# A change to a kernel

A Trainium2 kernel in raw Bass. Each change is traced through the code before it is run; then its result is given, and at the end why.

## The inputs

From the reference program:

~~~python
D_MODEL = 1024
BATCH = 1
SEQ = 256
DEPTH = 1
DEC_BATCH = 8
DEC_SEQ = 16
PAST_LEN = 256
CHUNK = 64
META = 16
HEAD_DIM = 64
MIX_WIDTH = D_MODEL
FOX_WIDTH = MIX_WIDTH // 2
FOX_HEADS = FOX_WIDTH // HEAD_DIM
DIFF_WIDTH = MIX_WIDTH - FOX_WIDTH
DIFF_HEADS = DIFF_WIDTH // (2 * HEAD_DIM)
N_IN = 3 * FOX_WIDTH + FOX_HEADS + 3 * DIFF_WIDTH
SPLITS = [int(i) for i in np.cumsum([FOX_WIDTH, FOX_WIDTH, FOX_WIDTH, FOX_HEADS, DIFF_WIDTH, DIFF_WIDTH, DIFF_WIDTH])[:-1]]
ROPE_THETA = 10000.0
Q_BLOCK = 128
N_EXPERTS = 32
TOP_K = 4
D_FF = D_MODEL
SWIGLU_LIMIT = 7.0
SWIGLU_ALPHA = 1.702
MOE_BLOCK = 128
RMS_EPS = 1e-6
FORGET_BIAS_INIT = 3.0
GAIN_NOISE = 0.01
LAMBDA_STD = 0.1
ROUTER_BIAS_STD = 0.01
BIAS_STD = 0.01
kernel_name = 'fox_diff_hybrid_stream_step'
F32 = jnp.float32
_drawn_inputs = setup_inputs
def setup_inputs(seed: int = 0) -> dict:
    key = jax.random.key(seed)
    ks = iter(jax.random.split(key, 32))
    def normal(shape, scale=1.0):
        return scale * jax.random.normal(next(ks), shape, F32)
    def gain(shape):
        return 1.0 + GAIN_NOISE * normal(shape)
    return {
        'x_prompt': normal((BATCH, SEQ, D_MODEL)),
        'x_sample': normal((DEC_BATCH, DEC_SEQ, D_MODEL)),
        'cache_fox_k': normal((DEPTH, DEC_BATCH, PAST_LEN, FOX_HEADS, HEAD_DIM)),
        'cache_fox_v': normal((DEPTH, DEC_BATCH, PAST_LEN, FOX_HEADS, HEAD_DIM)),
        'cache_fox_logf': jax.nn.log_sigmoid(FORGET_BIAS_INIT + normal((DEPTH, DEC_BATCH, PAST_LEN, FOX_HEADS))),
        'cache_diff_k': normal((DEPTH, DEC_BATCH, PAST_LEN, DIFF_HEADS, 2 * HEAD_DIM)),
        'cache_diff_v': normal((DEPTH, DEC_BATCH, PAST_LEN, DIFF_HEADS, 2 * HEAD_DIM)),
        'meta_tokens': normal((META, D_MODEL)),
        'attn_norm': gain((DEPTH, D_MODEL)),
        'w_in': normal((DEPTH, D_MODEL, N_IN), D_MODEL ** -0.5),
        'b_forget': FORGET_BIAS_INIT + normal((DEPTH, FOX_HEADS), 0.1),
        'fox_q_norm': gain((DEPTH, HEAD_DIM)),
        'fox_k_norm': gain((DEPTH, HEAD_DIM)),
        'diff_q_norm': gain((DEPTH, HEAD_DIM)),
        'diff_k_norm': gain((DEPTH, HEAD_DIM)),
        'lambda_q1': normal((DEPTH, HEAD_DIM), LAMBDA_STD),
        'lambda_k1': normal((DEPTH, HEAD_DIM), LAMBDA_STD),
        'lambda_q2': normal((DEPTH, HEAD_DIM), LAMBDA_STD),
        'lambda_k2': normal((DEPTH, HEAD_DIM), LAMBDA_STD),
        'diff_out_norm': gain((DEPTH, 2 * HEAD_DIM)),
        'w_out': normal((DEPTH, MIX_WIDTH, D_MODEL), MIX_WIDTH ** -0.5),
        'ffn_norm': gain((DEPTH, D_MODEL)),
        'w_router': normal((DEPTH, D_MODEL, N_EXPERTS), D_MODEL ** -0.5),
        'b_router': normal((DEPTH, N_EXPERTS), ROUTER_BIAS_STD),
        'w_gate_up': normal((DEPTH, N_EXPERTS, D_MODEL, 2 * D_FF), D_MODEL ** -0.5),
        'b_gate_up': normal((DEPTH, N_EXPERTS, 2 * D_FF), BIAS_STD),
        'w_down': normal((DEPTH, N_EXPERTS, D_FF, D_MODEL), D_FF ** -0.5),
        'b_down': normal((DEPTH, N_EXPERTS, D_MODEL), BIAS_STD),
    }
def setup_inputs(seed=0):
    import zlib
    import numpy as np
    out = dict(_drawn_inputs(seed))
    spreads = {}
    factors = {'fox_q_norm': 8.0,
     'fox_k_norm': 5.135,
     'diff_k_norm': 3.351,
     'b_gate_up': 8.0,
     'b_down': 8.0}
    for name, (base, spread) in spreads.items():
        noise = np.random.default_rng([zlib.crc32(name.encode()), seed]).standard_normal(out[name].shape)
        drawn = base * np.exp(spread * noise) if base else spread * noise
        out[name] = __import__('jax').numpy.asarray(drawn.astype(out[name].dtype))
    for name, factor in factors.items():
        out[name] = (out[name] * factor).astype(out[name].dtype)
    return out
~~~

## The kernel

This version passes the check below. Parts that the changes do not touch are left out, as marked.

~~~python
import concourse.bass as bass
from concourse import mybir
from contextlib import ExitStack
F32 = mybir.dt.float32
I32 = mybir.dt.int32
U32 = mybir.dt.uint32
ACT = mybir.ActivationFunctionType
ALU = mybir.AluOpType
AX = mybir.AxisListType
D = 1024
META, SEQ, BATCH_D, NEW, PAST = 16, 256, 8, 16, 256
HD = 64
# ... lines 13 to 15 left out
P = 128
KC = D // P
# ... lines 18 to 20 left out
TILES = [(0, META), (META, P), (META + P, P), (META + 2 * P, P)]
NTOK = META + SEQ + P
NKEY_P = META + SEQ
# ... lines 24 to 26 left out
CHUNKS_OVER = 3 * P // SLOTS - 1
PIECES = 12
RING = 8
SLOT_W = 2048
PIECE_W = 4096
# ... lines 32 to 37 stand in the diff
def constants():
    import numpy as np
    c = {}
    i = np.arange(P)
    c["ident"] = np.eye(P)
# ... lines 43 to 47 left out
    before = ((i[:, None] < i[None, :]) * 1.0).astype(np.float32)
# ... lines 49 to 60 left out
    out = np.concatenate([c[n] for n, _ in CONSTS], axis=1).astype(np.float32)
# ... lines 62 to 72 left out
def build(nc, io, out):
    ctx = ExitStack()
    with ctx:
        arena_t = ctx.enter_context(nc.sbuf_tensor("arena", [P, 53200], F32))
        arena = arena_t[:, :]
        psum = ctx.enter_context(nc.psum_tensor("psum", [P, 8 * 512], F32))
        banks = [psum[:, 512 * i:512 * (i + 1)] for i in range(8)]
        def sem(name):
            return ctx.enter_context(nc.semaphore(name))
        def at(off, n):
            return arena[:, off:off + n]
# ... lines 84 to 110 left out
        stat = at(take(48), 48)
        xeps = stat[:, 36:40]
        nc0 = take(NKEY_P)
        hnT = at3(take(8 * NTOK), 8, NTOK)
# ... lines 115 to 138 left out
        gains = at3(t0 + 3072, 4, HD)
# ... lines 140 to 143 left out
        junk = at(t0, 1024)
        xs = [at(14 * SLOT_W + 1024 * t, 1024) for t in range(4)]
        cache = [at((12 + 2 * i) * SLOT_W, 4096).rearrange("p (s t n) -> p s t n", s=4, t=2) for i in range(2)]
        nc_p = at(nc0, NKEY_P)
# ... lines 148 to 152 left out
        y = at3(a0, 3, D)
        x2n = at3(a0 + 3072, 3, D)
# ... lines 155 to 161 left out
        rows = at(a0 + 12288, D)
# ... lines 163 to 178 left out
        own_e = [at(nc0 + 128 * i, P) for i in range(2)]
        before, places = C["causal"], C["chunk"][:, 0:SLOTS]
        ovf = at(hn0 + 2928, 80)
        ovo = at(hn0 + 3008, 80)
        ovm = at(hn0 + 3088, 16)
        junk2 = act
# ... lines 185 to 190 stand in the diff
        s_vec, o_turned, o_copied, h_done = sem("s_vec"), sem("o_turned"), sem("o_copied"), sem("h_done")
        actT_done, actT_a, actT_v, down_done, rows_a, rows_v = [sem(n) for n in
            ("actT_done", "actT_a", "actT_v", "down_done", "rows_a", "rows_v")]
        s_x = [sem(f"s_x{t}") for t in range(4)]
        s_win = [sem(f"s_win{b}") for b in range(6)]
        s_wout = sem("s_wout")
        ring_in = [sem(f"ring_in{i}") for i in range(RING)]
        s_ck, s_cv = [sem("s_ck0"), sem("s_ck1")], [sem("s_cv0"), sem("s_cv1")]
        s_v3 = [sem("s_v3_0"), sem("s_v3_1")]
        s_lfc, s_lfn, s_lfout = sem("s_lfc"), sem("s_lfn"), sem("s_lfout")
        s_store = [sem("s_store0"), sem("s_store1")]
        s_vout = sem("s_vout")
        s_xr, s_wrt, s_bdn, s_bgu = sem("s_xr"), sem("s_wrt"), sem("s_bdn"), sem("s_bgu")
        s_bef = sem("s_bef")
        bias_done, bias_kept, chunk_kept = sem("bias_done"), sem("bias_kept"), sem("chunk_kept")
        gates_ready, selg_ready, h_rc = sem("gates_ready"), sem("selg_ready"), sem("h_rc")
        cum_done, ncs_ready, s_spread, spread = sem("cum_done"), sem("ncs_ready"), sem("s_spread"), sem("spread")
        s_yout = sem("s_yout")
        v_step, a_step, g_step = sem("v_step"), sem("a_step"), sem("g_step")
        sq_done, ms_done, rt_done, xn_done = sem("sq_done"), sem("ms_done"), sem("rt_done"), sem("xn_done")
        vec_T, gcol_done, xT_done, hnT_a, hnT_v = sem("vec_T"), sem("gcol_done"), sem("xT_done"), sem("hnT_a"), sem("hnT_v")
        z_done, z_sq, z_ms, z_rt, z_read, z_out, z_copied = [sem(n) for n in
            ("z_done", "z_sq", "z_ms", "z_rt", "z_read", "z_out", "z_copied")]
        z_scaled, z_T, zT_copied, ff_done = sem("z_scaled"), sem("z_T"), sem("zT_copied"), sem("ff_done")
        gain_ready, zero_ready, meta_v = sem("gain_ready"), sem("zero_ready"), sem("meta_v")
        lg_v, lg_a, lf_ready, lam_v, lam_a, comb_ready = [sem(n) for n in
            ("lg_v", "lg_a", "lf_ready", "lam_v", "lam_a", "comb_ready")]
        kc_T, kc_v, kc_a, kc_g = sem("kc_T"), sem("kc_v"), sem("kc_a"), sem("kc_g")
        scored, maxed, exped, normed, turned, turn_copied, mixed, mix_copied = [sem(n) for n in
            ("scored", "maxed", "exped", "normed", "turned", "turn_copied", "mixed", "mix_copied")]
        o_sq, o_ms, o_rt = sem("o_sq"), sem("o_ms"), sem("o_rt")
        o_done, y_added, h_sq, h_ms, h_rt, h_n = [sem(n) for n in ("o_done", "y_added", "h_sq", "h_ms", "h_rt", "h_n")]
        h_T, hT_a, hT_v, logit_done, top_done, gate_done, route_done = [sem(n) for n in
            ("h_T", "hT_a", "hT_v", "logit_done", "top_done", "gate_done", "route_done")]
        rank_done, table_done, first_table, p_first = [sem(n) for n in ("rank_done", "table_done", "first_table", "p_first")]
        last_sel, own_ready, places_ready = [sem(n) for n in ("last_sel", "own_ready", "places_ready")]
        sel_ready, selT_done, selT_copied, xg_done, xg_a, xg_v, piece_done = [sem(n) for n in
            ("sel_ready", "selT_done", "selT_copied", "xg_done", "xg_a", "xg_v", "piece_done")]
        glu_ready, sig_ready, act_ready, scat_done = [sem(n) for n in
            ("glu_ready", "sig_ready", "act_ready", "scat_done")]
        e_step, p_step = sem("e_step"), sem("p_step")
        BLOCKS = [(512, "k", 0), (1024, "v", 0), (2056, "k", 1), (0, "q", 0), (1544, "q", 1), (2568, "v", 1)]
        META_BLOCKS = [0, 1, 2, 5]
        units = [(bi, kind, g, t) for bi, (_, kind, g) in enumerate(BLOCKS[:5]) for t in (1, 2, 3)]
# ... lines 235 to 240 left out
        def rows_of(u):
            bi, _, _, t = units[u]
# ... lines 243 to 264 left out
        def last_of(bi):
            return max(i for i, x in enumerate(units) if x[0] == bi) + 1
# ... lines 267 to 277 left out
        rows_no = {i: n for n, i in enumerate(i for i in range(NA) if by_rows(i))}
        rms_no = {i: n for n, i in enumerate(i for i in range(NA) if att[i]["g"] == 1)}
        copies = [j for i in range(NA + 3) for j in (i - 3, i - 1) if 0 <= j < NA and by_rows(j) == (j == i - 3)]
        copy_no = {j: n + 1 for n, j in enumerate(copies)}
# ... lines 282 to 300 left out
        def piece_src(pair, r):
            e = pair * 2 + r % 2
            name, i = ("w_gate_up", r // 2) if r < 8 else ("w_down", (r - 8) // 2)
            rows_ = io[name][0, bass.ds(e, 1)].rearrange("a (p q) n -> p (a q n)", p=P)
# ... lines 305 to 332 left out
        def _(sp):
            sp.dma_start(ident, io["consts"][:, 0:P]).then_inc(s_ident, 16)
            for t in range(2):
                sp.dma_start(xs[1 + t], io["x_prompt"][0, P * t:P * (t + 1), :]).then_inc(s_x[1 + t], 16)
            def load_w_in(bi):
                c0 = BLOCKS[bi][0]
                sp.dma_start(slot(2 * bi, 2).rearrange("p (k n) -> p k n", k=8),
                             io["w_in"][0, :, c0:c0 + W].rearrange("(k p) n -> p k n", p=P)).then_inc(s_win[bi], 16)
            def load_first(k0, arrived):
                c0 = BLOCKS[0][0]
                sp.dma_start(slot(k0 // 4).rearrange("p (k n) -> p k n", k=4),
# ... lines 344 to 354 stand in the diff
                sp.dma_start(w_ff[:, :, 0:8], io["w_in"][0, :, 1536:1544].rearrange("(k p) n -> p k n", p=P)
                             ).then_inc(s_wff, 16)
            sp.dma_start(b_ff, io["b_forget"][0].partition_broadcast(P)).then_inc(s_bff, 16)
            for i, name in enumerate(("lambda_q1", "lambda_k1", "lambda_q2", "lambda_k2")):
                sp.dma_start(lamv[:, i], io[name][0].partition_broadcast(P)).then_inc(s_small, 16)
            sp.dma_start(rot.rearrange("p t c h -> p (t c h)"), io["rot"][:, :]).then_inc(s_rot, 16)
            load_w_in(2)
            sp.dma_start(gcol_x, io["ffn_norm"][0].rearrange("(p k) -> p k", p=P)).then_inc(s_gx, 16)
            sp.dma_start(b_rt, io["b_router"][0].partition_broadcast(P)).then_inc(s_small, 16)
            def load_cache(b, kv):
                i = b % 2
                for g, name in enumerate(("cache_fox_", "cache_diff_")):
                    sp.dma_start(cache[i][:, 2 * g + "kv".index(kv)],
                                 io[name + kv][0, b].rearrange("(t p) h d -> p t (h d)", p=P)
                                 ).then_inc((s_ck if kv == "k" else s_cv)[i], 16)
            def load_v3(b):
                for g, name in enumerate(("fox_v_s", "diff_v_s")):
                    sp.dma_start(v3[b % 2][META:META + NEW, g], out[name][0, b].rearrange("i h d -> i (h d)")
                                 ).then_inc(s_v3[b % 2], 16)
            for u, (bi, kind, g, t) in enumerate(units):
                r0, n = TILES[t]
                name = ("fox_", "diff_")[g] + kind
                if kind != "q":
                    dst = (out[name + "_p"][0, 0, r0:r0 + n].rearrange("r h d -> r (h d)") if t < 3 else
# ... lines 379 to 389 left out
                if u == 7:
                    for t_ in range(2):
                        sp.dma_start(lf_cache[:, t_], io["cache_fox_logf"][0, :, P * t_:P * (t_ + 1)].rearrange("b p h -> p b h")
                                     ).then_inc(s_lfc, 16)
                if u == 8:
                    load_cache(0, "k")
# ... lines 396 to 402 stand in the diff
                    sp.wait_ge(lf_ready, 1)
                    for t_ in range(3):
                        r0, n = TILES[t_]
                        sp.dma_start(out["fox_logf_p"][0, 0, r0:r0 + n], lf[0:n, t_]).then_inc(s_lfout, 16)
                    sp.dma_start(out["fox_logf_s"][0].rearrange("b i h -> (b i) h"), lf[:, 3]).then_inc(s_lfout, 16)
                    sp.wait_ge(s_lfout, 64)
                    sp.dma_start(lf_new[META:META + NEW], out["fox_logf_s"][0].rearrange("b i h -> i b h")).then_inc(s_lfn, 16)
                for bi in [b for b in range(6) if last_of(b) == u + 1]:
                    sp.wait_ge(z_done, u + 1)
                    if bi < 2:
                        for s in (2 * bi, 2 * bi + 1):
                            sp.dma_start(slot(s).rearrange("p (k n) -> p k n", k=2),
                                         io["w_out"][0, 2 * P * s:2 * P * (s + 1)].rearrange("(k p) n -> p k n", p=P)
# ... lines 416 to 425 left out
            for b in range(BATCH_D):
                sp.dma_start(TS[:, b], ncs[8 * b:8 * b + 8].unsqueeze(1).to_broadcast([8, NEW, NKEY_S])
# ... lines 428 to 436 left out
            sp.dma_start(before, io["before"][:, :]).then_inc(s_bef, 16)
            sp.wait_ge(kc_g, 2 * BATCH_D)
            for t in range(2):
                sp.dma_start(y[:, t], io["x_prompt"][0, P * t:P * (t + 1), :]).then_inc(s_xr, 16)
            sp.dma_start(y[:, 2], io["x_sample"].rearrange("b i n -> (b i) n")).then_inc(s_xr, 16)
# ... lines 442 to 446 left out
            sp.dma_start(w_rt, io["w_router"][0].rearrange("(k p) e -> p k e", p=P)).then_inc(s_wrt, 16)
# ... lines 448 to 450 left out
            for n in range(4):
                sp.dma_start(bgu4[E * n:E * (n + 1)], io["b_gate_up"][0, :, 512 * n:512 * (n + 1)]).then_inc(s_bgu, 16)
            for hf in range(2):
                sp.dma_start(bdn2[E * hf:E * (hf + 1)], io["b_down"][0, :, 512 * hf:512 * (hf + 1)]).then_inc(s_bdn, 16)
# ... lines 455 to 477 left out
            def over(p, r, at_):
                sp.wait_ge(piece_done, at_(PIECES, 0))
                for q in range(PIECES):
                    s, _, use = over_slot(q)
# ... lines 482 to 490 left out
        def _(g_):
            steps = [0]
            def link(ins):
                steps[0] += 1
                ins.then_inc(g_step, 1)
                g_.wait_ge(g_step, steps[0])
# ... lines 497 to 500 left out
            for u, (bi, kind, g, t) in enumerate(units):
# ... lines 502 to 527 left out
            def keys(s):
# ... lines 529 to 535 left out
                if s == 0:
                    new = TS[:, :, META + PAST:]
                    g_.wait_ge(s_spread, 16 * BATCH_D)
                    nc.gpsimd.tensor_tensor(new, new, C["smask"].unsqueeze(1).to_broadcast([P, BATCH_D, NEW]), ALU.add
# ... lines 540 to 555 left out
            def inverse(t):
# ... lines 557 to 561 left out
                nc.gpsimd.tensor_scalar(ms, ms, 1.0 / D, EPS, ALU.mult, ALU.add).then_inc(h_ms, 1)
# ... lines 563 to 574 left out
            def own_rows(u, pair):
                nc.gpsimd.tensor_copy(own_e[u].rearrange("p (x s) -> p x s", x=2),
                                      C["eye4"][:, bass.ds(pair * 2, 2)].unsqueeze(2).to_broadcast([P, 2, SLOTS])
# ... lines 578 to 626 left out
        def _(ac):
            steps = [0]
            def link(ins):
                steps[0] += 1
                ins.then_inc(a_step, 1)
# ... lines 632 to 640 stand in the diff
            def hn_evac(t):
# ... lines 642 to 666 stand in the diff
                    ac.wait_ge(lg_v, i)
                    nc.scalar.activation(ffl, ffl, f).then_inc(lg_a, 1)
                    if i == 1:
                        ac.wait_ge(lam_v, 1)
                        nc.scalar.activation(stat[:, 10:12], stat[:, 10:12], ACT.Exp).then_inc(lam_a, 1)
            def zT_evac(u):
                bi, kind, g, t = units[u]
                r0, n = TILES[t]
# ... lines 675 to 677 left out
                if kind == "k":
                    nc.scalar.activation(kT[g][:, :, r0:r0 + n], bank[:, :, 0:n], ACT.Copy).then_inc(zT_copied, 1)
                elif t < 3:
                    nc.scalar.activation(qT[g][:, :, P * (t - 1):P * t], bank, ACT.Copy).then_inc(zT_copied, 1)
                else:
                    for i in range(2):
                        half = slice(64 * i, 64 * i + 64)
                        last = nc.scalar.activation(qS[g][half, :, :, 16 * i:16 * i + 16],
                                                    bank[half].rearrange("p j (b i) -> p j b i", b=8), ACT.Copy)
                    last.then_inc(zT_copied, 1)
            def exps(i):
# ... lines 689 to 693 left out
                if x["where"] == "p":
                    for a in range(2):
                        last = nc.scalar.activation(probs2[i % 3][:, a, 0:x["nk"]], probs2[i % 3][:, a, 0:x["nk"]], ACT.Exp,
                                                    scale=-1.0, bias=stat[:, 12 + c + a:13 + c + a],
                                                    accum_out=stat[:, 18 + c + a:19 + c + a])
                else:
                    pr = probs[i % 3][:, 0:x["nk"]]
                    src = pr if x["g"] == 0 else banks[i % 2][:, 0:x["nk"]]
                    last = nc.scalar.activation(pr, src, ACT.Exp, scale=-1.0 if x["g"] == 0 else 1.0,
                                                bias=stat[:, 12 + c:13 + c], accum_out=stat[:, 18 + c:19 + c])
# ... lines 704 to 706 left out
            for u, (bi, kind, g, t) in enumerate(units):
# ... lines 708 to 712 left out
                if kind != "v":
# ... lines 714 to 717 left out
                    nc.scalar.activation(sq[rw], z, ACT.Square).then_inc(z_sq, 1)
                    ac.wait_ge(z_ms, m + 1)
                    nc.scalar.activation(ss8[rw, 1], ss8[rw, 0], ACT.Sqrt).then_inc(z_rt, 1)
                    late.append(u)
                else:
# ... lines 723 to 728 left out
                    nc.scalar.activation(dst, z, ACT.Copy, scale=stat[rw, t:t + 1]).then_inc(z_copied, 1)
                    if t == 0:
                        for i in range(2):
                            nc.scalar.activation(v3[i][0:META, g], z, ACT.Copy, scale=stat[rw, t:t + 1]).then_inc(meta_v, 1)
                if u == NU - 3:
                    nc.scalar.activation(stat[:, 40:41], stat[:, 8:9], ACT.Exp)
                if u == NU - 2:
# ... lines 736 to 741 stand in the diff
                    log_gates()
            while late:
                zT_evac(late.pop(0))
            def kc_evac(s):
# ... lines 746 to 751 left out
                nc.scalar.activation(kTc[s % 2][:, :, P:2 * P],
                                     kc_bank(s, 1).rearrange("p (j r) -> p j r", j=4), ACT.Copy).then_inc(kc_a, 1)
            def turn_evac(i):
# ... lines 755 to 761 left out
                if x["where"] == "p" and x["g"] == 0:
                    nc.scalar.activation(pT2[i % 2][:, :, 0:P * nf], pT_pair[:, :, 0:P * nf], ACT.Copy)
                    nc.scalar.activation(pT2[i % 2][0:nr, :, 2 * P:3 * P], pT_pair[0:nr, :, 2 * P:3 * P], ACT.Copy
# ... lines 765 to 770 left out
                nc.scalar.activation(dst[:, 0:P * nf], src[:, 0:P * nf], ACT.Copy)
                nc.scalar.activation(dst[0:nr, 2 * P:3 * P], src[0:nr, 2 * P:3 * P], ACT.Copy).then_inc(turn_copied, 1)
            def square_rows(i):
# ... lines 774 to 779 left out
                nc.scalar.activation(osq, banks[6 + i % 2][:, 0:P], ACT.Square,
                                     accum_out=stat[:, n % 2:n % 2 + 1]).then_inc(o_sq, 1)
# ... lines 782 to 796 left out
            def square(t):
                ac.wait_ge(y_added, 2 * t + 2)
                nc.scalar.activation(junk2, y[:, t], ACT.Square, accum_out=stat[:, 20 + t:21 + t]).then_inc(h_sq, 1)
            def square_half(hf):
                ac.wait_ge(y_added, 5 + hf)
                c = (22, 46)[hf]
                nc.scalar.activation(junk2[:, 0:512], y[:, 2, 512 * hf:512 * hf + 512], ACT.Square,
                                     accum_out=stat[:, c:c + 1]).then_inc(h_sq, 1)
            def scale(t):
                ac.wait_ge(h_rc, t + 1)
                nc.scalar.activation(x2n[:, t].rearrange("s (k p) -> s p k", k=8), y[:, t].rearrange("s (p k) -> s p k", k=8),
                                     ACT.Copy, scale=stat[:, 24 + t:25 + t]).then_inc(h_n, 1)
            def hT_evac(t, ks=(0, 1, 4, 5)):
# ... lines 810 to 812 left out
                for k in ks:
                    last = nc.scalar.activation(XTr[t][:, k], turned_row(k), ACT.Copy, scale=gcol[:, 8 + k:9 + k])
                last.then_inc(hT_a, 1)
            def gates(t):
                ac.wait_ge(top_done, t + 1)
                nc.scalar.activation(rt[:, 64 + 16 * t:68 + 16 * t], rt[:, 16 * t:16 * t + 4], ACT.Exp,
                                     bias=stat[:, 28 + t:29 + t], accum_out=stat[:, 32 + t:33 + t]).then_inc(gate_done, 1)
# ... lines 820 to 832 left out
            def gathered(at_, u):
                ac.wait_ge(xg_done, at_(2, 1))
                for k in range(4):
                    nc.scalar.activation(XT[u][:, k], banks[6][:, P * k:P * (k + 1)], ACT.Copy,
                                         scale=gcol_x[:, k:k + 1]).then_inc(xg_a, 1)
            def pair(at_, u, next_at=None):
# ... lines 839 to 844 left out
                nc.scalar.activation(actT[:, 0:4], banks[4].rearrange("p (c s) -> p c s", c=4), ACT.Copy).then_inc(actT_a, 1)
                ac.wait_ge(selT_done, at_(1, 1))
                nc.scalar.activation(gT, banks[3][:, 0:384], ACT.Copy).then_inc(selT_copied, 1)
                ac.wait_ge(down_done, at_(1, 1))
                nc.scalar.activation(rows[:, 0:512], banks[0], ACT.Copy).then_inc(rows_a, 1)
# ... lines 850 to 853 left out
            def over(p, r, at_):
# ... lines 855 to 857 left out
                nc.scalar.activation(stat[:, 40:41], stat[:, 20:21], ACT.Copy)
            over_blocks(ac, over)
        @block.vector
        def _(ve):
            steps = [0]
            def link(ins):
# ... lines 864 to 869 stand in the diff
            def hn_evac(t):
# ... lines 871 to 877 stand in the diff
                cols = slice(c[0], c[-1] + 1)
                ve.wait_ge(sq_done, n_)
                nc.vector.tensor_scalar(stat[:, cols], stat[:, cols], 1.0 / D, EPS, ALU.mult, ALU.add).then_inc(ms_done, 1)
                ve.wait_ge(ms_done, n_)
                link(nc.vector.tensor_scalar(xeps[:, cols], stat[:, cols], EPS, None, ALU.mult))
                ve.wait_ge(rt_done, n_)
                link(nc.vector.reciprocal(stat[:, cols], stat[:, 4 + c[0]:5 + c[-1]]))
# ... lines 885 to 891 stand in the diff
                link(nc.vector.tensor_scalar(gains[:, i], gains[:, i], HD ** -0.5, None, ALU.mult))
            def lambdas():
                ve.wait_ge(s_small, 16 * 5)
                for i in range(2):
                    link(nc.vector.tensor_tensor(lamv[:, 2 * i], lamv[:, 2 * i], lamv[:, 2 * i + 1], ALU.mult))
# ... lines 897 to 921 left out
            def gate_logs():
# ... lines 923 to 928 left out
                nc.vector.tensor_copy(lf_new[0:META], lf[0:META, 0:1].to_broadcast([META, 8, 8])).then_inc(lf_ready, 1)
# ... lines 930 to 933 left out
            def keep_bias(p):
                B = S_pair(0)
                causal = C["causal"].unsqueeze(1).to_broadcast([P, 2, P])
# ... lines 937 to 942 left out
            for u, (bi, kind, g, t) in enumerate(units):
# ... lines 944 to 955 left out
                ins = nc.vector.tensor_tensor(zn[rw].rearrange("p (h d) -> p h d", h=8), z,
                                              ss8[rw, 1].unsqueeze(2).to_broadcast([n, 8, HD]), ALU.mult)
# ... lines 958 to 968 left out
                ins = nc.vector.tensor_tensor(dst[rw].rearrange("p (h d) -> p h d", h=8),
                                              zn[rw].rearrange("p (h d) -> p h d", h=8),
                                              gains[rw, gi:gi + 1].to_broadcast([n, 8, HD]), ALU.mult)
                if g == 0:
                    ins.then_inc(z_out, 1)
                    ve.wait_ge(z_out, m + 1)
                    nc.vector.tensor_copy(stat[:, 9:10], stat[:, 8:9]).then_inc(z_scaled, 1)
                else:
                    ins.then_inc(z_scaled, 1)
# ... lines 978 to 986 stand in the diff
                    gate_logs()
                    lambda_maps()
                if m == 3:
                    gate_sums()
# ... lines 991 to 1003 left out
            def maxes(i):
# ... lines 1005 to 1007 left out
                if x["where"] == "p":
# ... lines 1009 to 1012 left out
                    for a in range(2):
                        last = nc.vector.tensor_tensor_reduce(
                            out=probs2[i % 3][:, a, 0:x["nk"]], in0=S_pair(i)[:, a, 0:x["nk"]], in1=masked(x, a),
                            scale=-1.0, scalar=3.0e38, op0=ALU.add, op1=ALU.min, accum_out=stat[:, c + a:c + a + 1])
# ... lines 1017 to 1022 left out
                if x["g"] == 0:
                    ve.wait_ge(spread, 1)
                    ve.wait_ge(turned, i - 2)
                    nc.vector.tensor_tensor_reduce(out=probs[i % 3][:, 0:x["nk"]], in0=src, in1=TS[:, x["b"]], scale=-1.0,
                                                   scalar=3.0e38, op0=ALU.add, op1=ALU.min, accum_out=out_
# ... lines 1028 to 1119 left out
            def route(t):
# ... lines 1121 to 1131 left out
                link(nc.vector.tensor_tensor(EQ[t], C["iota"][:, 0:E].unsqueeze(2).to_broadcast([P, E, TOPK]),
                                             ix[:, 0:TOPK].unsqueeze(1).to_broadcast([P, E, TOPK]), ALU.is_equal))
                nc.vector.tensor_reduce(M[:, t], EQ[t], AX.X, ALU.add).then_inc(route_done, 1)
            def gate(t):
# ... lines 1136 to 1139 left out
                link(nc.vector.tensor_tensor(EG, EQ[t], g4.unsqueeze(1).to_broadcast([P, E, TOPK]), ALU.mult))
# ... lines 1141 to 1231 left out
                gathered(at_, 0)
                ve.wait_ge(s_yout, at_(48, 64 - 48 * PAIRS))
                pair(at_, 0)
            over_blocks(ve, over)
# ... lines 1236 to 1253 stand in the diff
                pe.wait_ge(s_wff, 16)
                for k in range(8):
                    j = k % 4
                    last = mm(banks[6][32 * j:32 * j + 32, 0:NTOK], w_ff[:, k], hnT[:, k], start=(k < 4), stop=(k >= 4))
                last.then_inc(ff_done, 1)
            def gate_rows():
                pe.wait_ge(ff_copied, 1)
                pe.wait_ge(s_const, 16)
                for t_ in range(4):
                    r0, n = TILES[t_]
                    last = mm(banks[6][0:n, 448 + 8 * t_:456 + 8 * t_], ffc[:, r0:r0 + n], C["pick"], start=True, stop=True)
                last.then_inc(ffn_done, 1)
            def gate_cumulate():
                pe.wait_ge(lf_ready, 1)
                R, later = banks[6][0:8], C["cumul"][:, P:P + 1]
                mm(R[:, 0:META], lf[0:META, 0], C["cumul"][0:META, 0:META], start=True, stop=False, skip_group_check=True)
                mm(R[:, META:NKEY_P], lf[0:META, 0], later[0:META].to_broadcast([META, SEQ]), start=True, stop=False,
                   skip_group_check=True)
                mm(R[:, META:META + P], lf[:, 1], C["cumul"][:, 0:P], start=False, stop=False, skip_group_check=True)
                mm(R[:, META + P:NKEY_P], lf[:, 1], later.to_broadcast([P, P]), start=False, stop=False,
                   skip_group_check=True)
                mm(R[:, META + P:NKEY_P], lf[:, 2], C["cumul"][:, 0:P], start=False, stop=True,
                   skip_group_check=True).then_inc(ncp_done, 1)
            def turn_z(u):
# ... lines 1278 to 1283 left out
                for j in range(4):
                    last = nc.tensor.transpose(banks[2 + m % 2][:, P * j:P * j + n],
                                               zo[upto(is_o, u) % 2][rows_of(u), P * j:P * (j + 1)],
                                               ident[rows_of(u), rows_of(u)])
                last.then_inc(z_T, 1)
            def keep_table(p):
# ... lines 1290 to 1292 left out
                for a in range(2):
                    hs = slice(32 * a, 32 * a + 8)
                    last = mm(S_pair(0)[:, a, 0:NKEY_P], ident[hs, 2 * p + 33 * a:2 * p + 33 * a + 1].to_broadcast([8, P]),
                              nc_p[hs, 0:NKEY_P], start=True, stop=True)
                last.then_inc(bias_done, 1)
            def cum_cached():
# ... lines 1299 to 1303 left out
                mm(R[:, 0:NKEY_S], lf_new[0:META + NEW].rearrange("p b h -> p (b h)"), C["cumul_s"][0:META + NEW, :],
                   start=True, stop=False, skip_group_check=True)
                for t in range(2):
                    w = lf_cache[:, t].rearrange("p b h -> p (b h)")
                    mm(R[:, P * t:P * (t + 1)], w, C["cumul"][:, 0:P], start=False, stop=False, skip_group_check=True)
                    later = C["cumul"][:, P:P + 1]
                    if t == 0:
                        mm(R[:, P:PAST], w, later.to_broadcast([P, P]), start=False, stop=False, skip_group_check=True)
                    last = mm(R[:, PAST + META:NKEY_S], w, later.to_broadcast([P, NEW]), start=False, stop=(t == 1),
                              skip_group_check=True)
                last.then_inc(cum_done, 1)
            def scores(i):
# ... lines 1316 to 1324 left out
                if x["where"] == "p":
                    q0, j = P * x["qt"], x["j"]
                    for a in range(2):
                        half = slice(64 * a, 64 * a + 64)
                        last = mm(S_pair(i)[:, a, 0:nk], qT[g][half, j, q0:q0 + P], kT[g][half, j, 0:nk],
                                  start=True, stop=True)
                else:
# ... lines 1332 to 1336 left out
                    for j in range(4):
                        last = mm(S[32 * j:32 * j + 32, 0:nk], qS[g][:, j, b, :], kTc[g][:, j, :], start=True, stop=True)
                last.then_inc(scored, 1)
            late = []
            for u, (bi, kind, g, t) in enumerate(units):
                r0, n = TILES[t]
# ... lines 1343 to 1346 left out
                if u == meta0:
                    pe.wait_ge(s_win[5], 16)
                    for k in range(8):
                        for b, block_ in enumerate(META_BLOCKS):
                            wv = slot(2 * block_, 2).rearrange("p (k n) -> p k n", k=8)
                            last = mm(banks[7][32 * b:32 * b + META, :], hnT[:, k, 0:META], wv[:, k],
                                      start=(k == 0), stop=(k == 7))
                            if k == 7:
                                last.then_inc(z_done, 1)
                elif t != 0:
                    if t == 1:
                        pe.wait_ge(s_win[bi], 16)
# ... lines 1359 to 1367 stand in the diff
                        if is_n(units[i]):
                            pe.wait_ge(z_read, upto(is_n, i + 1))
                        else:
                            pe.wait_ge(z_copied, i + 1 - upto(is_n, i + 1))
                    wv = slot(2 * bi, 2).rearrange("p (k n) -> p k n", k=8)
                    for k in range(8):
                        if u == 0 and k == 4:
                            pe.wait_ge(s_win0b, 16)
                        if u == NU - 1 and k == 4:
                            turn_z(late.pop(0))
                        last = mm(z_bank(u), hnT[:, k, r0:r0 + n], wv[:, k], start=(k == 0), stop=(k == 7))
# ... lines 1379 to 1398 left out
            def turn_cache(s):
# ... lines 1400 to 1408 left out
                for t in range(2):
                    for j in range(4):
                        last = nc.tensor.transpose(kc_bank(s, t)[:, P * j:P * (j + 1)],
                                                   cache[b % 2][:, 2 * g, t, P * j:P * (j + 1)], ident)
                    last.then_inc(kc_T, 1)
            def turn_probs(i):
# ... lines 1415 to 1420 left out
                if x["where"] == "p":
# ... lines 1422 to 1426 left out
                    for a in range(2 - x["g"]):
                        for c, n, place in key_tiles(x):
                            last = nc.tensor.transpose(banks[4 + a][0:n, P * place:P * (place + 1)],
                                                       probs2[i % 3][:, a, c:c + n], ident)
# ... lines 1431 to 1435 left out
                for c, n, place in key_tiles(x):
                    cols = pr[:, c:c + n]
                    dst = banks[2 + i % 2][0:n, P * place:P * (place + 1)]
                    if joined:
                        last = mm(dst, cols, comb, start=True, stop=True)
                    else:
                        last = nc.tensor.transpose(dst, cols, ident)
                last.then_inc(turned, 1)
            def mix(i):
# ... lines 1445 to 1450 left out
                if x["where"] == "p":
# ... lines 1452 to 1455 left out
                    for n_, (c, n, place) in enumerate(tiles):
                        first, final = n_ == 0, n_ == len(tiles) - 1
                        vr = V[:, place, g] if place < 2 else v3[0][0:META, g]
                        if g == 0:
                            for a in range(2):
                                last = mm(O[64 * a:64 * a + 64, 0:P], vr[:, v0 + 64 * a:v0 + 64 * a + 64],
                                          pT2[i % 2][0:n, a, P * place:P * (place + 1)], start=first, stop=final)
                        else:
                            last = mm(O[:, 0:P], pT2[i % 2][0:n, 0, P * place:P * (place + 1)], vr[:, v0:v0 + P],
# ... lines 1465 to 1477 left out
            def turn_out(i):
                pe.wait_ge(o_copied, rows_no[i] + 1)
                nc.tensor.transpose(banks[6 + i % 2][:, 256:384], o_rows, ident).then_inc(o_turned, 1)
# ... lines 1481 to 1534 left out
            def ranks_of_two():
# ... lines 1536 to 1539 left out
                mm(R[:, E:2 * E], before, M[:, 1], start=False, stop=False, skip_group_check=True).then_inc(rank_done, 1)
                for t in range(2):
                    mm(banks[4][:, 0:E], C["ones"], M[:, t], start=(t == 0), stop=False)
            def ranks_of_last():
# ... lines 1544 to 1546 left out
                mm(R[:, 2 * E:3 * E], before, M[:, 2], start=False, stop=True, skip_group_check=True).then_inc(rank_done, 1)
            def totals():
                mm(banks[4][:, 0:E], C["ones"], M[:, 2], start=False, stop=True).then_inc(rank_done, 1)
# ... lines 1550 to 1685 left out
def kernel(**inputs):
# ... lines 1687 to 1690 left out
    arrays, io, out = {}, {}, {}
    consts, rot, before = constants()
    for name, a in [(n, inputs[n]) for n in _INS] + [("consts", consts), ("rot", rot), ("before", before)]:
        a = np.ascontiguousarray(a)
        arrays[f"in_{name}"] = a
        io[name] = nc.dram_tensor(f"in_{name}", a.shape, mybir.dt.from_np(a.dtype), kind="ExternalInput").ap()
# ... lines 1697 to 1701 left out
~~~

## The check

Each version is built for the chip and then run in the instruction-level simulator with its race detector on. The run must end, and the outputs must be finite and agree with the reference within bounds. A version can fail by a data race, a semaphore race, a deadlock, NaN or inf, wrong values, a read of memory that it has not written, or a refusal by the build. The simulator fills memory that was never written with NaN and refuses most reads of bytes that still belong to an earlier tile.

## Change 1, to the kernel above

~~~diff
--- before.py
+++ after.py
@@ -32,6 +32,7 @@
 LEAD = 2
 Y_BASE = 6
 X_ORDER = (1, 2, 3, 0)
+X_BANK = (6, 2, 6, 0)
 LOG_UNIT = 4
 CONSTS = [("ident", 128), ("eye4", 32), ("pick", 8), ("smask", 16), ("ones", 128), ("iota", 64), ("own", 128), ("maps", 2),
           ("cumul", 130), ("cumul_s", 288), ("offs", 8), ("causal", 128), ("chunk", 128)]
@@ -185,6 +186,7 @@
         ident = C["ident"]
         s_const, s_rot, s_small, s_wff = sem("s_const"), sem("s_rot"), sem("s_small"), sem("s_wff")
         s_ident, s_win0b, s_bff, wff_zero = sem("s_ident"), sem("s_win0b"), sem("s_bff"), sem("wff_zero")
+        busy_ready = sem("busy_ready")
         ff_copied, ffn_done, ncp_done, x_scale = sem("ff_copied"), sem("ffn_done"), sem("ncp_done"), sem("x_scale")
         s_gains = sem("s_gains")
         s_gx = sem("s_gx")
@@ -344,11 +346,10 @@
                              io["w_in"][0, P * k0:P * (k0 + 4), c0:c0 + W].rearrange("(k p) n -> p k n", p=P)
                              ).then_inc(arrived, 16)
             load_first(0, s_win[0])
+            load_first(4, s_win0b)
             sp.dma_start(xs[3], io["x_sample"].rearrange("b i n -> (b i) n")).then_inc(s_x[3], 16)
-            load_first(4, s_win0b)
-            for j in range(8):
-                sp.dma_start(xs[0][META * j:META * (j + 1)], io["meta_tokens"][:, :]).then_inc(s_x[0], 16)
             load_w_in(1)
+            sp.dma_start(xs[0], io["meta_tokens"][:, :].unsqueeze(0).to_broadcast([8, META, D])).then_inc(s_x[0], 16)
             sp.dma_start(consts_all[:, P:], io["consts"][:, P:]).then_inc(s_const, 16)
             with nc.allow_non_contiguous_dma(reason="eight columns of w_in"):
                 sp.wait_ge(wff_zero, 1)
@@ -396,7 +397,7 @@
                     load_cache(0, "v")
                 if u == 10:
                     sp.wait_ge(xT_done, 4)
-                    sp.wait_ge(sq_done, 2)
+                    sp.wait_ge(sq_done, 3)
                     load_cache(1, "k")
                     load_cache(1, "v")
                 if u == 6:
@@ -632,9 +633,8 @@
                 ac.wait_ge(a_step, steps[0])
             for i, (name, n) in enumerate((("attn_norm", 8), ("ffn_norm", 8), ("diff_out_norm", 1))):
                 ac.dma_start(vecs[8 * i:8 * i + n], io[name][0].rearrange("(k p) -> k p", p=P)).then_inc(s_vec, 16)
-            for i, name in enumerate(("fox_q_norm", "fox_k_norm", "diff_q_norm", "diff_k_norm")):
-                ac.dma_start(gains[:, i], io[name][0].partition_broadcast(P)).then_inc(s_gains, 16)
             ac.wait_ge(gain_ready, 1)
+            nc.scalar.activation(stat[:, 40:41], stat[:, 8:9], ACT.Copy)
             ac.wait_ge(vec_T, 1)
             nc.scalar.activation(gcol[:, 0:17], banks[0][:, 480:497], ACT.Copy).then_inc(gcol_done, 1)
             ac.wait_ge(gcol_done, 1)
@@ -642,25 +642,32 @@
                 r0, n = TILES[t]
                 ac.wait_ge(xT_done, X_ORDER.index(t) + 1)
                 for k in range(4):
-                    last = nc.scalar.activation(hnT[:, k, r0:r0 + n], banks[2 * t][:, P * k:P * k + n], ACT.Copy,
+                    last = nc.scalar.activation(hnT[:, k, r0:r0 + n], banks[X_BANK[t]][:, P * k:P * k + n], ACT.Copy,
                                                 scale=gcol[:, k:k + 1])
                 last.then_inc(hnT_a, 1)
             def x_squares(t):
-                ac.wait_ge(s_x[t], 16 if t else 128)
-                return nc.scalar.activation(junk if t else xs[0], xs[t], ACT.Square, accum_out=stat[:, t:t + 1])
+                ac.wait_ge(s_x[t], 16)
+                return nc.scalar.activation(junk if t in (1, 2) else xs[t], xs[t], ACT.Square, accum_out=stat[:, t:t + 1])
             for t in (1, 2):
                 hn_evac(t)
-            for t in (1, 2, 3):
+            for t in (1, 2):
                 link(x_squares(t))
             nc.scalar.activation(stat[:, 8:9], stat[:, 8:9], ACT.Square).then_inc(sq_done, 1)
+            for i, name in enumerate(("fox_q_norm", "fox_k_norm", "diff_q_norm", "diff_k_norm")):
+                ac.dma_start(gains[:, i], io[name][0].partition_broadcast(P)).then_inc(s_gains, 16)
             ac.wait_ge(ms_done, 1)
-            nc.scalar.activation(stat[:, 5:8], stat[:, 1:4], ACT.Sqrt).then_inc(rt_done, 1)
+            nc.scalar.activation(stat[:, 5:7], stat[:, 1:3], ACT.Sqrt).then_inc(rt_done, 1)
             hn_evac(3)
+            def sample_rows():
+                link(x_squares(3))
+                nc.scalar.activation(stat[:, 8:9], stat[:, 8:9], ACT.Square).then_inc(sq_done, 1)
+                ac.wait_ge(ms_done, 2)
+                nc.scalar.activation(stat[:, 7:8], stat[:, 3:4], ACT.Sqrt).then_inc(rt_done, 1)
             def meta_rows():
                 hn_evac(0)
                 link(x_squares(0))
                 nc.scalar.activation(stat[:, 45:46], stat[:, 45:46], ACT.Square).then_inc(sq_done, 1)
-                ac.wait_ge(ms_done, 2)
+                ac.wait_ge(ms_done, 3)
                 nc.scalar.activation(stat[:, 4:5], stat[:, 0:1], ACT.Sqrt).then_inc(rt_done, 1)
             def log_gates():
                 for f, i in ((ACT.Exp, 1), (ACT.Ln, 2)):
@@ -736,6 +743,8 @@
                     exps(0)
                 while late and late[0] <= u - 2 and (u >= NU - 2 or late[0] < meta0 + 2):
                     zT_evac(late.pop(0))
+                if u == 0:
+                    sample_rows()
                 if u == 1:
                     meta_rows()
                 if u == LOG_UNIT:
@@ -864,6 +873,7 @@
                 steps[0] += 1
                 ins.then_inc(v_step, 1)
                 ve.wait_ge(v_step, steps[0])
+            nc.vector.memset(at(nc0, 2 * P), 1.0).then_inc(busy_ready, 1)
             link(nc.vector.memset(stat, 1.0))
             nc.vector.tensor_copy(stat[:, 9:10], stat[:, 8:9]).then_inc(gain_ready, 1)
             ve.wait_ge(gcol_done, 1)
@@ -871,7 +881,7 @@
                 r0, n = TILES[t]
                 ve.wait_ge(xT_done, X_ORDER.index(t) + 1)
                 for k in range(4):
-                    last = nc.vector.tensor_scalar(hnT[:, 4 + k, r0:r0 + n], banks[2 * t + 1][:, P * k:P * k + n],
+                    last = nc.vector.tensor_scalar(hnT[:, 4 + k, r0:r0 + n], banks[X_BANK[t] + 1][:, P * k:P * k + n],
                                                    gcol[:, 4 + k:5 + k], None, ALU.mult)
                 last.then_inc(hnT_v, 1)
             def x_scales(n_, c):
@@ -885,7 +895,7 @@
                 nc.vector.tensor_copy(stat[:, 9:10], stat[:, 8:9]).then_inc(x_scale, 1)
             for t in (1, 2):
                 hn_evac(t)
-            x_scales(1, (1, 2, 3))
+            x_scales(1, (1, 2))
             hn_evac(3)
             ve.wait_ge(s_gains, 16 * 4)
             for i in (0, 2):
@@ -978,9 +988,11 @@
                     ve.wait_ge(z_scaled, m + 1)
                 if u in TABLE_AT:
                     keep_bias(TABLE_AT[u])
+                if m == 0:
+                    x_scales(2, (3,))
                 if m == 1:
                     hn_evac(0)
-                    x_scales(2, (0,))
+                    x_scales(3, (0,))
                 if m == 2:
                     lambdas()
                     gate_logits()
@@ -1236,18 +1248,22 @@
         @block.tensor
         def _(pe):
             mm = nc.tensor.matmul
+            pe.wait_ge(busy_ready, 1)
+            for _ in range(4):
+                mm(banks[5][:, 0:2 * P], at(nc0, P), at(nc0, 2 * P), start=True, stop=True, skip_group_check=True)
             pe.wait_ge(s_ident, 16)
             pe.wait_ge(s_vec, 48)
             nc.tensor.transpose(banks[0][:, 480:497], vecs[0:17], ident[0:17, 0:17]).then_inc(vec_T, 1)
             def turn_x(t):
                 n = TILES[t][1]
-                pe.wait_ge(s_x[t], 16 if t else 128)
+                pe.wait_ge(s_x[t], 16)
                 for k in range(8):
-                    last = nc.tensor.transpose(banks[2 * t + k // 4][:, P * (k % 4):P * (k % 4) + n],
+                    last = nc.tensor.transpose(banks[X_BANK[t] + k // 4][:, P * (k % 4):P * (k % 4) + n],
                                                xs[t][0:n, P * k:P * (k + 1)], ident[0:n, 0:n])
                 last.then_inc(xT_done, 1)
             for t in (1, 2):
                 turn_x(t)
+            mm(banks[5][:, 0:P], ident, ident, start=True, stop=True, skip_group_check=True)
             def gate_products():
                 pe.wait_ge(hnT_a, 4)
                 pe.wait_ge(hnT_v, 4)
@@ -1359,9 +1375,6 @@
                     if u < 3:
                         pe.wait_ge(hnT_a, u + 1)
                         pe.wait_ge(hnT_v, u + 1)
-                    if u in (0, 1):
-                        pe.wait_ge(hnT_a, 2)
-                        pe.wait_ge(hnT_v, 2)
                     wide = wide_before(u)
                     if len(wide) >= 2:
                         i = wide[-2]
~~~

### Trace

1. Hunks in order.
- `X_BANK = (6, 2, 6, 0)`: t=1 goes to banks 2/3, t=2 to 6/7, t=3 to 0/1, t=0 to 6/7. They were 2t and 2t+1.
- New semaphore `busy_ready`.
- SP: `load_first(4, s_win0b)` goes ahead of `xs[3]`; the eight meta DMAs become one broadcast DMA, after `load_w_in(1)`.
- SP at u=10: `sq_done` 2 becomes 3.
- ACT: the gain DMAs move later; an added copy `stat[40] <- stat[8]`.
- ACT: `hn_evac` by `X_BANK`; `x_squares` wait, output and split; new `sample_rows`; `meta_rows` waits for `ms_done` 3.
- ACT loop: `sample_rows()` at u=0.
- DVE: memset of 256 columns at `nc0`; `hn_evac` banks; `x_scales(1, (1, 2))`, `x_scales(2, (3,))` at m=0, `x_scales(3, (0,))` at m=1.
- PE: four matmuls to bank 5, one more after the turns, `turn_x` banks, removed waits `hnT_a`/`hnT_v` >= 2 for u in (0, 1).

2. Are t=2 and t=0 safe sharing banks 6/7? t=0 is fourth in `X_ORDER`. Its transposes must follow the evacuation of t=2, that is `hnT_a` and `hnT_v` at 2. Unit 1 makes PE wait for exactly that (`u + 1` = 2). The call of `turn_x(0)` is in left-out lines, so its place relative to unit 1 cannot be read. `gate_products` writes bank 6 only after both counts reach 4, which covers the evacuation of t=0.

3. Does t=3 in bank 0 destroy columns 480:497, which hold the turned gains? ACT reads them into `gcol` before `hn_evac(1)`, so a PE wait for `hnT_a` >= 1, made at u=0, orders that read first. The call of `turn_x(3)` is left out as well; it is safe if it comes after unit 0's waits.

4. Removed waits: unit 0 needs `hnT` of t=1 (count 1) and unit 1 that of t=2 (count 2). Both remain through `if u < 3`. The extra demand at u=0 fits a `z_bank` that used to hold t=2's transposes, though the definition of `z_bank` is left out.

5. New matmuls. `at(nc0, P)` and `at(nc0, 2 * P)` are written by the memset that increments `busy_ready`, and PE waits for 1. 256 output columns fit one 512-word bank. The second kind reads `ident` after `s_ident` 16. Nothing printed reads bank 5 from them, and a later group's `start=True` overwrites. The Trainium skill states that matmuls start and complete in program order.

6. Broadcast DMA: source [8, 16, 1024] onto `xs[0]` [128, 1024]. The spread into `TS[:, b]` has the same form, three source dims onto 128 rows. One DMA increments by 16, and both `turn_x` and `x_squares` now wait for 16. Closed.

7. In-place squares: `x_squares(3)` writes `xs[3]`, which PE transposes. ACT passed `hn_evac(3)`, which waits for `xT_done` >= 3, so that read is complete. `load_cache(1)` overwrites these columns only after `xT_done` 4 and `sq_done` 3. The third `sq_done` increment is that of `meta_rows`, and ACT links each square before it. Counts: `sq_done`, `ms_done` and `rt_done` each go 1 (t=1,2), 2 (t=3), 3 (t=0), matching `n_`.

8. Deadlock at m=0? DVE waits for `sq_done` 2, which ACT gives right after unit 0's square root and needs only `s_x[3]`. ACT then waits for `ms_done` 2, which DVE gives from `x_scales(2)`. No cycle.

9. The helper column `stat[:, 8:9]`. `sample_rows` ends its squares with `nc.scalar.activation(stat[:, 8:9], stat[:, 8:9], ACT.Square).then_inc(sq_done, 1)`, a write by ACT. Formerly the only such write came before `sq_done` 1, and `meta_rows` uses column 45 instead. Who reads column 8 on another engine? DVE does, in the tail of `x_scales` and in every g=0 normalised unit: `nc.vector.tensor_copy(stat[:, 9:10], stat[:, 8:9]).then_inc(z_scaled, 1)`.

10. Unit 0 by hand. `BLOCKS[0]` is `(512, "k", 0)`, so u=0, m=0, kind k, g=0.
- ACT: squares z (`z_sq`), waits for `z_ms` 1, takes the root (`z_rt` 1), appends 0 to `late`. The tests for `NU - 3` and `NU - 2` do not hold, and `late[0] <= u - 2` is 0 <= -2, false. Then `sample_rows()`: wait `s_x[3]` >= 16, square xs[3], `link` on `a_step` (ACT's own), write column 8.
- DVE: multiplies z by `ss8[rw, 1]`, the reciprocal of that root, applies the gains, increments `z_out`, waits for `z_out` 1, reads column 8, increments `z_scaled`. Only then, at m=0, `x_scales(2, (3,))` waits for `sq_done` 2.

11. Is there a line that orders the two? ACT would need `z_scaled` 1 or something later from DVE before its write. After `z_rt` its only waits are `s_x[3]` and its own `a_step`. The lines of this path after the root are printed; the gap there is in the `else` branch for v units. In the other direction, the `sq_done` 2 wait stands after DVE's read, so it does not order the read behind the write. The `z_ms` wait covers only DVE work before the root, such as the copy in `x_scales(1, ...)`. Neither order is enforced. The value stays 1.0 either way, but it is a write and a read of the same bytes by two engines.

12. Remaining place: `x_scale` now counts 1, 2, 3. Its waiters are left out; a meta reader still waiting for 2 would pass before `stat[:, 0:1]` is scaled. This is unresolved.

13. Weighing: banks, counts and the new operands mostly close. The unordered pair on `stat[:, 8:9]` is there in unit 0 on every schedule, and the values it leaves are harmless, so the race detector is what should object. A data race is the forecast.

Verdict before the run: it fails with a data race (chance of passing: 6 in 100).

### Result

The version failed with a data race.

~~~text
RaceCondition: Single-core race (core 0)
READ(arena) without proper synchronization with prior op WRITE(arena) which is Activation instruction #29, but this READ is only synchronized with Activation instructions through #27.
Prior Instruction I-1185 : ACT Activation wait:S[a_step]>=3 out=[dt.float32@arena_set+34314:[[53200, 128], [1, 1]]] in=[dt.float32@arena_set+34314:[[53200, 128], [1, 1]], 0, 1, 0] func=ActivationFunctionType.Square  update:S[sq_done]++1
Current Instruction I-1984 : DVE TensorCopy wait:S[z_out]>=1 out=[dt.float32@arena_set+34315:[[53200, 128], [1, 1]]] in=[dt.float32@arena_set+34314:[[53200, 128], [1, 1]]]  update:S[z_scaled]++1
~~~

## Trying a fix

Steps 9 to 11 found this fault. The prior ACT Square on column 34314 is the second `sq_done` increment, inside `sample_rows`; the current DVE copy reads 34314, `stat[:, 8:9]`, for `z_scaled`. The helper needs a column that DVE does not read here: column 45, as in `meta_rows`.

~~~diff
--- before.py
+++ after.py
@@ -661,5 +661,5 @@
             def sample_rows():
                 link(x_squares(3))
-                nc.scalar.activation(stat[:, 8:9], stat[:, 8:9], ACT.Square).then_inc(sq_done, 1)
+                nc.scalar.activation(stat[:, 45:46], stat[:, 45:46], ACT.Square).then_inc(sq_done, 1)
                 ac.wait_ge(ms_done, 2)
                 nc.scalar.activation(stat[:, 7:8], stat[:, 3:4], ACT.Sqrt).then_inc(rt_done, 1)
~~~

ACT's second helper write no longer touches column 8. Column 45 holds 1.0 from the memset, and `meta_rows` uses it again only after `sample_rows` has waited for `ms_done` 2, so the two helpers are ordered. Counts stay the same. The remaining risk lies in left-out waiters: one on `x_scale` may now be a count short for t=3 or t=0, and bank reuse may hide another race. A pass is more likely than not. Chance of passing: 77 in 100.

The patched version passed the check.

The run confirms that the patch cures the fault: the helper square and the DVE copy no longer share bytes, with no wait added, no overlap given up and every part of the change kept. The `x_scale` and bank risks named in the forecast rested on left-out lines, and the run showed no fault there. An ACT wait for `z_scaled` 1 before the square would also order the pair, with more order than needed. The patched version was not run on a chip.

## Why change 1 failed

The rule, from the message, is that a read must be synchronized with a prior write of its bytes by another engine. Before the change, the last such write of column 8 made the increment of `sq_done` to 1, and the Vector engine waits for that count in its first `x_scales` call, ahead of every unit's copy.

On a chip the column holds 1.0 from the memset and 1.0 squared is 1.0, and the copy only carries a semaphore increment. The code therefore suggests no wrong value; only the checker objects (not run on a chip).

The trace in hindsight. Steps 9 to 11 decided it.

Step 9's "Formerly the only such write came before `sq_done` 1" holds: that square itself makes the increment to 1, so a wait for 1 covers it.

Step 7's counts recount correctly: `sq_done`, `ms_done` and `rt_done` reach 1, 2 and 3.

Step 3 rested on the unprinted call of `turn_x(3)`, step 2 on that of `turn_x(0)`, step 4 on the unprinted `z_bank`. Step 12's doubt about `x_scale` waiters concerns unprinted lines. The patched version passes with those parts unchanged, so the simulator found no fault in them.

To carry over. When a change adds or moves a dummy instruction that exists only to carry a semaphore increment, check the scratch word it writes against every other engine's reads and writes of that word, and find the wait that orders each such pair, even if the value never changes.
